# A change to a kernel

A Trainium2 kernel in raw Bass. Each change is traced through the code before it is run; then its result is given, and at the end why.

## The inputs

From the reference program:

~~~python
D_MODEL = 1024
BATCH = 1
SEQ = 512
DEPTH = 2
P_DIM = 256
D_FF = 2816
ML_HEADS = 4
ML_QK_DIM = 64
ML_V_DIM = 128
ML_CHUNK = 64
SW_Q_HEADS = 8
SW_KV_HEADS = 2
SW_HEAD_DIM = 64
WINDOW = 128
REL_BUCKETS = 32
REL_MAX_DIST = 128
EPS = 1e-6
ML_QK_W = ML_HEADS * ML_QK_DIM
ML_V_W = ML_HEADS * ML_V_DIM
SW_Q_W = SW_Q_HEADS * SW_HEAD_DIM
SW_KV_W = SW_KV_HEADS * SW_HEAD_DIM
SPLITS = (ML_QK_W, ML_QK_W, ML_V_W, ML_V_W, ML_HEADS, ML_HEADS, SW_Q_W, SW_KV_W, SW_KV_W, D_MODEL, D_MODEL)
D_IN = 2 * ML_QK_W + 2 * ML_V_W + 2 * ML_HEADS + SW_Q_W + 2 * SW_KV_W + 2 * D_MODEL
CHUNK = 128
D_MIX = D_MODEL
GMLP_HEADS = 4
GMLP_HEAD_DIM = 64
GMLP_W = GMLP_HEADS * GMLP_HEAD_DIM
SSD_HEADS = 6
SSD_HEAD_DIM = 64
SSD_W = SSD_HEADS * SSD_HEAD_DIM
SSD_GROUPS = 2
SSD_STATE = 64
SSD_CONV = 4
SSD_XBC = SSD_W + 2 * SSD_GROUPS * SSD_STATE
MLA_HEADS = 6
MLA_NOPE = 64
MLA_ROPE = 32
MLA_V = 64
MLA_W = MLA_HEADS * MLA_V
MLA_Q_RANK = 384
MLA_KV_RANK = 256
ROPE_BASE = 10000.0
def setup_inputs(seed=0):
    out = dict(first_inputs(seed))
    for name, value in second_inputs(seed + 1).items():
        if name != "x":
            out[name + "_2"] = value
    return out
def setup_inputs(seed=0):
    import zlib
    import numpy as np
    out = dict(_drawn_inputs(seed))
    spreads = {}
    factors = {'b_igate': 64.0,
     'q_norm': 6.9,
     'k_norm': 5.016,
     'sinks': 8.0,
     'ple_norm': 3.348,
     'norm_mix_g_2': 3.145,
     'gmlp_v_norm_g_2': 8.0,
     'gmlp_b_s_2': 8.0,
     'ssd_conv_b_2': 3.773,
     'ssd_norm_g_2': 18.49,
     'mla_q_norm_g_2': 8.0,
     'mla_kv_norm_g_2': 8.0,
     'norm_mlp_g_2': 2.956,
     'final_norm_g_2': 7.833,
     'ssd_d_2': 8.0}
    for name, (base, spread) in spreads.items():
        noise = np.random.default_rng([zlib.crc32(name.encode()), seed]).standard_normal(out[name].shape)
        drawn = base * np.exp(spread * noise) if base else spread * noise
        out[name] = __import__('jax').numpy.asarray(drawn.astype(out[name].dtype))
    for name, factor in factors.items():
        out[name] = (out[name] * factor).astype(out[name].dtype)
    return out
~~~

## The kernel

This version passes the check below. Parts that the changes do not touch are left out, as marked.

~~~python
from contextlib import ExitStack
import concourse.bass as bass
from concourse import mybir
F32 = mybir.dt.float32
F32R = mybir.dt.float32r
BF16 = mybir.dt.bfloat16
ALU = mybir.AluOpType
ACT = mybir.ActivationFunctionType
AX = mybir.AxisListType
P = 128
S = 512
D = 1024
KT = D // P
NT = S // P
EPS = 1e-6
# ... lines 16 to 19 left out
SW_H = 8
# ... lines 21 to 31 left out
MLA_H = 6
MLA_D = 96
# ... lines 34 to 36 left out
MLA_SCALE = 1.0 / float(MLA_D) ** 0.5
RAW_SLOTS = 2
SPLIT_SLOTS = 4
TILE_BANKS = 4
AHEAD = SPLIT_SLOTS - 1
SLAB = 1024
# ... lines 43 to 46 left out
S2_IN, S2_QB, S2_KVB, S2_OUT, S2_MLP = 0, 18, 21, 24, 32
T2_IN, T2_QB, T2_KVB, T2_OUT, T2_MLP = 0, 18, 24, 31, 39
# ... lines 49 to 51 left out
Q_MIX, Q_MLP, Q_CQ, Q_CKV, Q_SSD, Q_GV, Q_CB, Q_CW, R2 = 0, 8, 16, 19, 21, 24, 26, 31, 51
# ... lines 53 to 57 left out
class Block1:
    base_slab, slabs, base_tile, tiles = 0, B1_SLABS, 0, B1_TILES
    norms, base_norm = 4, 0
class Block2:
    base_slab, slabs = 2 * B1_SLABS, B2_SLABS
    base_tile, tiles = 2 * B1_TILES, B2_TILES
# ... lines 64 to 66 left out
def at(layer, per_layer, const, i=None, step=0):
    e = const if layer is None else layer * per_layer + const
    return e if i is None else e + i * step
def program(nc, a):
    ctx = ExitStack()
    with ctx:
# ... lines 73 to 81 left out
        def sem(name):
            return ctx.enter_context(nc.semaphore(name))
        par2 = place("par2", [P, R2])
        p2 = place("p2", [P, 2 * R2 + KT])
        first_gains = place("first_gains", [P, 5 * KT])
        small = place("small", [P, 64])
# ... lines 88 to 97 left out
        xh = place("xh", [P, KT, S], F32R)
        xl = place("xl", [P, KT, S], F32R)
        raw = [place(f"raw{n}", [P, SLAB]) for n in range(RAW_SLOTS)]
        wh = [place(f"wh{n}", [P, SLAB], F32R) for n in range(SPLIT_SLOTS)]
        wl = [place(f"wl{n}", [P, SLAB], F32R) for n in range(SPLIT_SLOTS)]
        tmp_all = place("tmp_all", [P, 4, S])
        tmp = [tmp_all[:, n, :] for n in range(4)]
        rstd = place("rstd", [P, S])
        acc = place("acc", [P, S])
        var = place("var", [P, S])
        const = place("const", [P, CONSTS])
        ones = place("ones", [P, P])
# ... lines 110 to 114 left out
        mask16 = place("mask16", [P, 2, P], BF16, offset=union)
# ... lines 116 to 121 left out
        bias = place("bias", [P, SW_H, 2 * P])
        rope = place("rope", [P, S], offset=bias_at)
        region = cursor[0]
        assert region % 2048 == 0
        def at_kb(name, kb, shape, dt=F32):
            return place(name, shape, dt, offset=region + int(kb * 1024))
# ... lines 128 to 150 left out
        gate = [at_kb(f"gate{n}", kb, [P, S])
                for n, kb in enumerate((80, 82, 84, 86, 44, 46, 48, 42, 58, 60, 62, 64, 66))] + tmp[0:3]
# ... lines 153 to 161 left out
        pth = at_kb("pth", 20, [P, 2, S], F32R)
        ptl = at_kb("ptl", 24, [P, 2, S], F32R)
        proj2 = at_kb("proj2", 0, [P, 18, S])
        q96 = at_kb("q96", 0, [MLA_D, MLA_H, S])
# ... lines 166 to 172 stand in the diff
        ckl = at_kb("ckl", 68, [P, 2, S], F32R)
        gv_sq = at_kb("gv_sq", 72, [P, 2, S])
        gv_tok = at_kb("gv_tok", 76, [P, NT, 2 * P])
        ws_t = at_kb("ws_t", 80, [P, 4, P])
# ... lines 177 to 179 left out
        sd_w = at_kb("sd_w", 77, [P, 1280])
        sd_p = at_kb("sd_p", 82, [P, 1280])
        y_sq = at_kb("y_sq", 77, [P, 3, S])
        c_sq = at_kb("c_sq", 14, [P, 5, S])
# ... lines 184 to 190 stand in the diff
        ident = const[:, C_IDENT:C_IDENT + P]
        dup = [const[:, c:c + P] for c in (C_DUP0, C_DUP1)]
        mask_qs = const[:, C_MQS:C_MQS + P]
        mask_sq = const[:, C_MSQ:C_MSQ + P]
        tri_st = const[:, C_TRI:C_TRI + P]
        bank = [ctx.enter_context(nc.psum_tensor(f"bank{n}", [P, S], F32)) for n in range(4)]
        mb = ctx.enter_context(nc.psum_tensor("mb", [P, 4, S], F32))
        B4, B5, B6, B7 = (mb[:, n, :] for n in range(4))
        scratch = nc.dram_tensor("toeplitz_rows", [SW_H, P, TOEP], F32, kind="Internal").ap()
        names = """split_done slab_used hi_ready tile_ready tile_evacuated setup_first setup_const setup_rows setup_rel
# ... lines 201 to 207 left out
            sig_done mixed_ready p_landed p_turned pt_split sg_done kr_landed
            gelu_done gv_squared gv_ss gv_inv gv_rs gv_normed gv_turned gv_copied ws_landed ws_turned ws_copied
            gm_psum gm_done conv_done conv_silu z_silu xs_turned xs_copied
# ... lines 211 to 217 stand in the diff
        q_landed = [sem(f"q_landed{n}") for n in range(RAW_SLOTS)]
        raw_landed = [sem(f"raw_landed{n}") for n in range(RAW_SLOTS)]
        s = type("Sems", (), sm)
        def tiles_out(B, L, t, i=None, step=0):
            return at(L, B.tiles, B.base_tile + t + 1 + TILE_BANKS, i, step)
        def tiles_in(B, L, t, i=None, step=0):
            return at(L, B.tiles, B.base_tile + t + 1, i, step)
# ... lines 225 to 230 left out
        def _(sp):
# ... lines 232 to 260 left out
            with sp.Fori(0, 2) as L:
# ... lines 262 to 264 left out
                sp.dma_start(bias[:], bass.AP(scratch.tensor, P - 1, [[TOEP - 1, P], [P * TOEP, SW_H], [1, 2 * P]]))\
                  .wait_op(s.tile_evacuated, need, "sem-ge").then_inc(s.toep_in, 16)
# ... lines 267 to 273 left out
                sp.dma_start(sinks_now[:], a["sinks"][bass.ds(L, 1), :].to_broadcast([P, SW_H])).then_inc(s.small_landed, 16)
# ... lines 275 to 289 left out
                for j in range(KT):
                    if j == 5:
                        need = sp.lower_val(tiles_out(Block1, L, T_FFN2 + 51))
                        sp.dma_start(p_tok[:], a["p"][bass.ds(L, 1), 0].rearrange("l (t p) c -> p (l t) c", p=P))\
                          .wait_op(s.tile_evacuated, need, "sem-ge").then_inc(s.p_landed, 16)
# ... lines 295 to 298 left out
            sp.dma_start(rope[:], a["rope_pack"]).then_inc(s.rope_landed, 16)
            with sp.Fori(0, 2) as L:
                B = Block2
                w_in = a["w_in_2"]
                def part(kt, c, c0, c1):
                    return lambda r: r[:, 0:kt * c].rearrange("p (k c) -> p k c", k=kt)[:, :, c0:c1]
                for u, tile in enumerate(ORDER2):
                    if u == 4:
                        need = sp.lower_val(at(L, B.tiles, B.base_tile + TILE_BANKS))
                        sp.dma_start(ws_raw[:], a["gmlp_w_s_2"][bass.ds(L, 1)].rearrange("l h t s -> t (l h) s"))\
                          .wait_op(s.tile_evacuated, need, "sem-ge").then_inc(s.ws_landed, 16)
# ... lines 310 to 383 left out
        def _(pe):
            def take_slab(B, L, n, i=None, step=0):
                pe.wait_ge(s.split_done, at(L, B.slabs, B.base_slab + n + 1 + RAW_SLOTS, i, step))
                return wh[n % SPLIT_SLOTS], wl[n % SPLIT_SLOTS]
            def open_tile(B, L, t, i=None, step=0):
                pe.wait_ge(s.tile_evacuated, at(L, B.tiles, B.base_tile + t + 1, i, step))
                return bank[(B.base_tile + t) % TILE_BANKS]
            def three(out, ah, al, bh, bl, first, last, new=False):
                one = pe.matmul(out, ah, bh, start=first, stop=False)
                if new:
                    one.then_inc(s.slab_used, 1)
                pe.matmul(out, ah, bl, start=False, stop=False)
                return pe.matmul(out, al, bh, start=False, stop=last)
            def unit(B, L, n, t, rh, rl, i=None, step=0, tstep=None, wait_k=None, width=P, kts=KT, c0=0, pitch=P,
                     new=True, inc=1, part_ready=s.xl_ready):
# ... lines 399 to 441 left out
            def turn(out, in_, k=P):
                if k == P:
                    return pe.transpose(out, in_, ident)
                return pe.matmul(out, in_, const[0:k, C_IDENT:C_IDENT + k], start=True, stop=True)
# ... lines 446 to 466 left out
            def ffn(L, k, n, t, wh_count):
# ... lines 468 to 471 left out
                for half in range(2):
                    n0, t0 = n + 2 * FT + half * (FT // 2), t + 2 * FT + 4 * half
                    def down(q, i=None):
# ... lines 475 to 478 left out
                        for kk_ in range(2):
                            kt = 2 * q + kk_ if i is None else i * 8 + (2 * q + kk_)
                            first, end = i is None and q == 0 and kk_ == 0, q == FT // 2 - 1 and kk_ == 1
                            for d in range(4):
# ... lines 483 to 486 left out
                                last = three(out, h[:, c:c + P], l[:, c:c + P], hh[:, kt, :], hl[:, kt, :], first, end,
                                             new=kk_ == 0 and d == 0)
# ... lines 489 to 496 left out
            def mlstm(L):
# ... lines 498 to 531 left out
                for h in range(ML_H):
# ... lines 533 to 544 left out
                    def values(j):
                        if j == 0 and h:
                            pe.wait_ge(s.num_sq, at(L, ML_H, h))
                        if j == 0 and not h:
                            pe.wait_ge(s.v_copied, at(L, 5, 4))
                        pe.wait_ge(s.p_ready, at(L, 16, 4 * h + j + 1))
                        o = ML_OFF[j]
                        pj = ml_p[:, o:o + S - j * P]
                        pe.matmul(B6[:, j * P:S], mv_tok[:, j, h * P:(h + 1) * P], pj, start=j == 0, stop=j == 3)
                        pe.matmul(B7[32 * h:32 * h + 32, j * P:S], ones[:, 0:32], pj, start=j == 0, stop=j == 3)\
                          .then_inc(s.pv_done, 1)
# ... lines 556 to 675 left out
            def ple(L):
# ... lines 677 to 688 left out
                for j in range(KT):
                    end = j == KT - 1
                    unit(Block1, L, S_PLE + 8 + j // 4, T_PLE + KT + j, pth, ptl, kts=2, c0=(j % 4) * P, pitch=S,
                         new=j % 4 == 0, inc=3 if end else 1)
# ... lines 693 to 705 left out
            def query_unit(L, h):
                unit(Block2, L, S2_QB + h // 2, T2_QB + h, cqh, cql, kts=3, c0=(h % 2) * P, pitch=2 * P,
                     new=h % 2 == 0)
# ... lines 709 to 743 left out
            def ssd(L):
# ... lines 745 to 758 left out
                def products(g):
                    for j in range(NT):
# ... lines 761 to 767 left out
                        pe.matmul(mb[:, 1 + j % 2, 0:S - j * P], conv[64 * g:64 * g + 64, 3, j * P:(j + 1) * P],
                                  conv[64 * g:64 * g + 64, 4, j * P:S], start=True, stop=True).then_inc(s.cb_ready, 1)
# ... lines 770 to 813 left out
            def mla(L):
# ... lines 815 to 822 left out
                last.then_inc(s.y_ss, 1)
# ... lines 824 to 826 left out
                pe.wait_ge(s.acc_made, at(L, 1, 1))
                for t in range(NT):
                    last = pe.matmul(B4[:, t:t + 1], tmp[2][64:65, t * P:(t + 1) * P], ones[64:65, 0:1], start=True, stop=True)
                last.then_inc(s.rk_psum, 1)
                def values(part):
                    n = S2_KVB + 1 + part
                    take_slab(B, L, n)
                    h, l = wh[n % SPLIT_SLOTS], wl[n % SPLIT_SLOTS]
                    for t in range(NT):
                        if part == 0:
                            open_tile(B, L, T2_KVB + 3 + t)
                        out = bank[(B.base_tile + T2_KVB + 3 + t) % TILE_BANKS][:, part * 192:part * 192 + 192]
                        for k in range(2):
                            c, tok = k * 192, slice(t * P, (t + 1) * P)
                            first = pe.matmul(out, ckh[:, k, tok], h[:, c:c + 192], start=k == 0, stop=False)
                            if t == 0 and k == 0:
                                first.then_inc(s.slab_used, 1)
                            pe.matmul(out, ckh[:, k, tok], l[:, c:c + 192], start=False, stop=False)
                            last = pe.matmul(out, ckl[:, k, tok], h[:, c:c + 192], start=False, stop=k == 1)
# ... lines 846 to 860 stand in the diff
                    if c >= TILE_BANKS:
                        pe.wait_ge(s.ae_ready, at(L, 24, c - TILE_BANKS + 1))
                    out = bank[c % TILE_BANKS]
                    pe.matmul(out[:, 0:(n + 1) * P], q96[:, h, n * P:(n + 1) * P], k96[:, h, 0:(n + 1) * P],
                              start=True, stop=False)
                    pe.matmul(out[:, n * P:(n + 1) * P], mask16[:, 0, :], mask16[:, 1, :], start=False, stop=True)\
# ... lines 867 to 904 stand in the diff
                    if half == 0:
                        first_units(B, L, n0, t0, 1)
                    with pe.Fori(1 - half, HALF2 // 4) as i:
                        for u in range(4):
                            unit(B, L, n0 + u, t0 + u, xh, xl, i, 4)
                    for dh in range(2):
                        n1, t1 = n0 + HALF2 + 8 * dh, t0 + HALF2 + 4 * dh
                        def down(q, i=None):
                            take_slab(B, L, n1 + q, i, 4)
                            h, l = wh[(n1 + q) % SPLIT_SLOTS], wl[(n1 + q) % SPLIT_SLOTS]
# ... lines 915 to 917 left out
                            for kk_ in range(2):
                                kt = 2 * q + kk_ if i is None else i * 8 + (2 * q + kk_)
                                first, end = i is None and q == 0 and kk_ == 0, q == 7 and kk_ == 1
                                for d in range(4):
# ... lines 922 to 925 left out
                                    last = three(out, h[:, c:c + P], l[:, c:c + P], hh[:, kt, :], hl[:, kt, :],
                                                 first, end, new=kk_ == 0 and d == 0)
                                    if end:
                                        last.then_inc(s.tile_ready, 2 if half and dh and d == 3 else 1)
# ... lines 930 to 941 left out
        def _(act):
            def round_hi(B, L, n, i=None, step=0):
# ... lines 944 to 952 left out
                act.activation(wh[n % SPLIT_SLOTS][:], raw[n % RAW_SLOTS][:], ACT.Copy).then_inc(s.hi_ready, 1)
            def ahead(B, L, n, count, i=None, step=0):
                for k in range(count):
                    if n + k + AHEAD < B.slabs:
                        round_hi(B, L, n + k + AHEAD, i, step)
            def square_half(B, L, k, half):
# ... lines 959 to 961 left out
                act.activation(tmp_all[:], x_sb[:, 4 * half:4 * half + 4, :], ACT.Square).then_inc(s.sq_ready, 1)
# ... lines 963 to 972 left out
            def ffn(L, k, n, t, silu0):
                norm(Block1, L, k, n)
                def pair(f, i=None):
                    act.wait_ge(s.tile_evacuated, tiles_out(Block1, L, t + 2 * f, i, 4))
                    act.activation(tmp[f % 2][:], tmp[f % 2][:], ACT.Silu).then_inc(s.silu_done, 1)
# ... lines 978 to 991 left out
            def mlstm(L):
                act.wait_ge(s.tile_evacuated, tiles_out(Block1, L, T_IN + 11))
# ... lines 994 to 1000 left out
                act.activation(e1[:], e2[:], ACT.Ln, bias=1.0).then_inc(s.log1p, 1)
                ahead(Block1, L, S_IN + 12, 3)
                act.wait_ge(s.ml_rows_done, at(L, 1, 1))
                act.activation(var[0:ML_H, :], ml_rows[7][:], ACT.Exp, scale=-1.0).then_inc(s.emt_done, 1)
                ahead(Block1, L, S_IN + 15, 1)
                def weights(h):
# ... lines 1007 to 1009 left out
                    for j in range(NT):
# ... lines 1011 to 1013 left out
                        last = act.activation(ml_w[:, o:o + P], neg_md[:, j * P:(j + 1) * P], ACT.Exp,
                                              bias=c_col[:, j, h:h + 1])
                        if j < NT - 1:
                            last = act.activation(ml_w[:, o + P:o + S - j * P], neg_m[:, (j + 1) * P:S], ACT.Exp,
                                                  bias=c_col[:, j, h:h + 1])
# ... lines 1019 to 1029 left out
            def swa(L):
# ... lines 1031 to 1042 left out
                for b in range(8):
# ... lines 1044 to 1046 left out
                    for i in range(SW_G):
                        act.activation(lg[:, b % 2, i, lo:2 * P], lg[:, b % 2, i, lo:2 * P], ACT.Exp,
                                       bias=small[:, 4 + i:5 + i], accum_out=small[:, 12 + i:13 + i])
# ... lines 1050 to 1063 left out
            def ple(L):
                norm(Block1, L, 3, S_PLE)
                for j in range(KT):
                    act.wait_ge(s.tile_evacuated, tiles_out(Block1, L, T_PLE + j))
# ... lines 1068 to 1093 left out
            def copy_x(j):
                act.activation(x_sb[:, j, :], x_banks[j], ACT.Copy).then_inc(s.setup_copied, 1)
# ... lines 1096 to 1123 left out
            def gmlp(L):
                for u in range(4):
                    act.wait_ge(s.tile_evacuated, tiles_out(Block2, L, T2_IN + u))
# ... lines 1127 to 1132 left out
                act.activation(tmp[1][:], tmp[0][:], ACT.Sqrt).then_inc(s.gv_rs, 1)
                ahead(Block2, L, S2_IN + 6, 4)
            def ssd(L):
                act.wait_ge(s.conv_done, at(L, 1, 1))
                act.activation(conv[:], conv[:], ACT.Silu).then_inc(s.conv_silu, 1)
# ... lines 1138 to 1144 left out
                act.activation(tmp[3][0:SSD_H, :], tmp[1][0:SSD_H, :], ACT.Ln, bias=1.0).then_inc(s.dt_log, 1)
                ahead(Block2, L, S2_IN + U_Z + 1, 1)
                def weights(h):
                    act.wait_ge(s.abc_copied, at(L, SSD_H, h + 1))
                    for j in range(NT):
# ... lines 1150 to 1152 left out
                        last = act.activation(sd_w[:, o:o + P], tmp[1][:, j * P:(j + 1) * P], ACT.Exp,
                                              bias=a_col[:, j, h:h + 1])
                        if j < NT - 1:
                            last = act.activation(sd_w[:, o + P:o + S - j * P], tmp[0][:, (j + 1) * P:S], ACT.Exp,
                                                  bias=a_col[:, j, h:h + 1])
# ... lines 1158 to 1160 left out
                act.wait_ge(s.tile_evacuated, tiles_out(Block2, L, T2_IN + U_Z + 2))
                act.activation(proj2[:, 4:7, :], proj2[:, 4:7, :], ACT.Silu).then_inc(s.z_silu, 1)
                for h in range(SSD_H):
                    if h < SSD_H - 1:
                        weights(h + 1)
                    if h == 3:
                        act.wait_ge(s.tile_evacuated, tiles_out(Block2, L, T2_IN + U_C + 4))
                        act.activation(c_sq[:], proj2[:, 13:18, :], ACT.Square).then_inc(s.c_squared, 1)
                    ahead(Block2, L, S2_IN + U_C + 1 + h, 1)
                    if h == 4:
                        act.wait_ge(s.c_inv, at(L, 1, 1))
                        act.activation(tmp[2][:], tmp[2][:], ACT.Sqrt).then_inc(s.c_rs, 1)
                act.wait_ge(s.c_bc, at(L, 1, 1))
                act.activation(var[:], B5, ACT.Copy).then_inc(s.c_scaled, 1)
            def mla(L):
                act.wait_ge(s.y_done, at(L, 3, 3))
                act.activation(y_sq[:], conv[:, 0:3, :], ACT.Square).then_inc(s.y_squared, 1)
                ahead(Block2, L, S2_QB + 2, 1)
                act.wait_ge(s.rot_done, at(L, 2, 1))
                act.activation(k96[64:MLA_D, :, :], k_rot[64:MLA_D, None, :].to_broadcast([32, MLA_H, S]), ACT.Copy)\
# ... lines 1181 to 1205 stand in the diff
                    act.wait_ge(s.am_ready, at(L, 24, c + 1))
                    if c >= 4:
# ... lines 1208 to 1217 stand in the diff
                for n in range(AHEAD):
                    round_hi(B, L, n)
                norm(B, L, 0, S2_IN)
# ... lines 1221 to 1223 left out
                ahead(B, L, S2_OUT, 8)
                square_half(B, L, 1, 0)
                norm(B, L, 1, S2_MLP)
                with act.Fori(1, 2 * FT2 // 4 - 2) as i:
                    ahead(B, L, S2_MLP, 4, i, 4)
                ahead(B, L, B2_SLABS - 8, 2)
                square_half(B, L, B.norms, 0)
                ahead(B, L, B2_SLABS - 6, 6)
            norm(Last, None, 0, None)
        @block.vector
        def _(dve):
            def split(hi, lo, src):
                dve.tensor_copy(hi, src)
                dve.drain()
                return dve.tensor_tensor(lo, src, hi.bitcast(F32), ALU.subtract)
# ... lines 1239 to 1242 left out
            def read_tile(B, L, t, out, scale, i=None, step=0, rows=(0, P), inc=1):
                dve.wait_ge(s.tile_ready, tiles_in(B, L, t, i, step))
                r0, r1 = rows
                return dve.tensor_tensor(out, bank[(B.base_tile + t) % TILE_BANKS][r0:r1, :], scale[r0:r1, :], ALU.mult)\
                          .then_inc(s.tile_evacuated, inc)
# ... lines 1248 to 1267 left out
            def norm(B, L, k, g):
# ... lines 1269 to 1277 left out
                invert(var[:], B4, 1.0 / D).then_inc(s.inv_var, 1)
# ... lines 1279 to 1281 left out
            def add_x(B, L, t, j, scale=1.0, inc=1):
                dve.wait_ge(s.tile_ready, tiles_in(B, L, t))
                dve.scalar_tensor_tensor(out=x_sb[:, j, :], in0=bank[(B.base_tile + t) % TILE_BANKS][:], scalar=scale,
                                         in1=x_sb[:, j, :], op0=ALU.mult, op1=ALU.add).then_inc(s.tile_evacuated, inc)
            dve.wait_ge(s.setup_t, 1)
            dve.tensor_copy(g_first, B7[:, 0:KT]).then_inc(s.setup_read, 1)
# ... lines 1288 to 1300 left out
            def ffn(L, k, g, g_next, t, silu0):
                norm(Block1, L, k, g)
                def pair(f, i=None):
# ... lines 1304 to 1311 left out
                    split(hh[:, j, :], hl[:, j, :], us[:]).then_inc(s.hidden_ready, 1)
# ... lines 1313 to 1319 left out
            def mlstm(L):
# ... lines 1321 to 1326 left out
                dve.tensor_scalar(fp[:], fp[:], b_gate_now[:, 1:2], None, ALU.add).then_inc(s.gate_pre, 1)
                for t in range(NT):
                    dve.wait_ge(s.v_turned, at(L, 5, t + 1))
                    dve.tensor_copy(mv_tok[:, t, :], mb[:, 2 + t % 2, :]).then_inc(s.v_copied, 1)
# ... lines 1331 to 1533 left out
            def gmlp(L):
# ... lines 1535 to 1539 left out
                invert(tmp[0][:], B4, 1.0 / (2 * P)).then_inc(s.gv_inv, 1)
                dve.wait_ge(s.ws_turned, at(L, 1, 1))
                dve.tensor_tensor(ws_t[:], B7.rearrange("p (h t) -> p h t", h=4),
                                  tri_st[:, None, :].to_broadcast([P, 4, P]), ALU.mult).then_inc(s.ws_copied, 1)
# ... lines 1544 to 1569 left out
            def ssd(L):
# ... lines 1571 to 1582 left out
                dve.tensor_tensor_scan(acc[0:SSD_H, :], ones[0:SSD_H, 0:1].to_broadcast([SSD_H, S]), tmp[0][0:SSD_H, :], 0.0,
                                       ALU.mult, ALU.add).then_inc(s.dt_rows_done, 1)
# ... lines 1585 to 1589 left out
                def products(g):
                    for j in range(NT):
                        o, w = ML_OFF[j], S - j * P
                        dve.wait_ge(s.cb_ready, at(L, 8, 4 * g + j + 1))
                        dve.tensor_copy(cb[:, o:o + w], mb[:, 1 + j % 2, 0:w]).then_inc(s.cb_copied, 1)
                def decays(h):
                    dve.wait_ge(s.abc_ready, at(L, SSD_H, h + 1))
                    dve.tensor_copy(tmp[0][:], B4)
                    dve.tensor_tensor(tmp[1][:].rearrange("p (t q) -> p t q", t=NT), B4.rearrange("p (t q) -> p t q", t=NT),
                                      mask_sq[:, None, :].to_broadcast([P, NT, P]), ALU.add).then_inc(s.abc_copied, 1)
# ... lines 1600 to 1611 left out
                for h in range(SSD_H):
# ... lines 1613 to 1629 left out
                    elif h == 4:
                        dve.wait_ge(s.c_ss, at(L, 1, 1))
                        dve.tensor_scalar(tmp[2][0:64, :], B5[0:64, :], 1.0 / 384, EPS, ALU.mult, ALU.add)
                        dve.tensor_scalar(tmp[2][64:P, :], B5[64:P, :], 1.0 / 256, EPS, ALU.mult, ALU.add)
                        dve.drain()
                        dve.reciprocal(tmp[2][:], tmp[2][:]).then_inc(s.c_inv, 1)
                        for k in range(2):
                            split(xh[:, k, :], xl[:, k, :], proj2[:, k, :])
                        dve.drain()
                    if h % 2:
# ... lines 1640 to 1642 left out
                        dve.scalar_tensor_tensor(out=conv[:, tile, :], in0=conv[:, tile, :], scalar=d_skip_now[:, tile:tile + 1],
                                                 in1=mb[:, 2 + tile % 2, :], op0=ALU.mult, op1=ALU.add)
                        dve.drain()
                        dve.tensor_tensor(conv[:, tile, :], proj2[:, 4 + tile, :], conv[:, tile, :], ALU.mult)\
                           .then_inc(s.y_done, 1)
            def mla(L):
# ... lines 1649 to 1655 stand in the diff
                    t, other = T2_QB + h, swapped[h % 2]
                    src = bank[(B.base_tile + t) % TILE_BANKS]
                    dve.wait_ge(s.tile_ready, tiles_in(B, L, t))
                    dve.tensor_tensor(other[rows, :], src[again, :], acc[again, :], ALU.mult)
                    dve.tensor_tensor(q96[:, h, :], src[0:MLA_D, :], acc[0:MLA_D, :], ALU.mult).then_inc(s.tile_evacuated, 1)
                    dve.drain()
                    dve.tensor_tensor(q96[rows, h, :], q96[rows, h, :], other[rows, :], ALU.add)
                for h in range(4):
                    query(h)
                dve.tensor_tensor(k_rot[rows, :], proj2[rows, 12, :], rope[rows, :], ALU.mult)
                dve.drain()
# ... lines 1667 to 1676 stand in the diff
                for i in range(3):
                    t = T2_KVB + i
                    src = bank[(B.base_tile + t) % TILE_BANKS]
                    dve.wait_ge(s.tile_ready, tiles_in(B, L, t))
# ... lines 1681 to 1730 stand in the diff
                dve.tensor_copy(par2[:], p2[:, bass.ds(L * R2, R2)])
                dve.drain()
                norm(B, L, 0, g_first)
# ... lines 1734 to 1736 left out
                for j in range(KT):
                    add_x(B, L, T2_OUT + j, j)
                first_half(B, L, 1, par2[:, Q_MLP:Q_MLP + KT])
                norm(B, L, 1, par2[:, Q_MLP:Q_MLP + KT])
                for half in range(2):
                    t0 = T2_MLP + half * (HALF2 + 8)
                    with dve.Fori(0, HALF2 // 4) as i:
                        for f in range(4):
                            ta, tb = tmp[f % 2], tmp[2 + f % 2]
# ... lines 1746 to 1750 left out
                            split(hh[:, j, :], hl[:, j, :], tb[:]).then_inc(s.hidden_ready, 1)
# ... lines 1752 to 1762 left out
            for c in range(2 * NT):
                t, side = c // 2, c % 2
                dve.wait_ge(s.fin_turned, c + 1)
                dve.tensor_copy(out_tok[:, t, side * S:(side + 1) * S], mb[:, c % 4, :]).then_inc(s.fin_copied, 1)
# ... lines 1767 to 1769 left out
def constants(np):
# ... lines 1771 to 1773 left out
    for half in range(2):
# ... lines 1775 to 1791 left out
    rope = np.ones((P, S), np.float32)
# ... lines 1793 to 1817 left out
~~~

## The check

Each version is built for the chip and then run in the instruction-level simulator with its race detector on. The run must end, and the outputs must be finite and agree with the reference within bounds. A version can fail by a data race, a semaphore race, a deadlock, NaN or inf, wrong values, a read of memory that it has not written, or a refusal by the build. The simulator fills memory that was never written with NaN and refuses most reads of bytes that still belong to an earlier tile.

## Change 1, to the kernel above

~~~diff
--- before.py
+++ after.py
@@ -166,7 +166,8 @@
         k96 = at_kb("k96", 12, [MLA_D, MLA_H, S])
         conv = at_kb("conv", 36, [P, 5, S])
         xs_tok = at_kb("xs_tok", 46, [P, NT, 384])
-        v_tok = at_kb("v_tok", 46, [P, NT, 384])
+        v_tok = at_kb("v_tok", 81, [P, NT, MLA_H, 65])
+        o_tok = at_kb("o_tok", 46, [P, NT, 384])
         cqh = at_kb("cqh", 52, [P, 3, S], F32R)
         cql = at_kb("cql", 58, [P, 3, S], F32R)
         ckh = at_kb("ckh", 64, [P, 2, S], F32R)
@@ -184,7 +185,7 @@
         k_rot = at_kb("k_rot", 26, [P, S])
         swapped = [at_kb(f"swapped{n}", 28 + 2 * n, [P, S]) for n in range(2)]
         prob = at_kb("prob", 60, [P, 4, S])
-        prob_t = [at_kb(f"prob_t{n}", kb, [P, NT, S]) for n, kb in ((0, 72), (1, 52))]
+        prob_t = at_kb("prob_t", 52, [P, 4, S])
         y_sb = at_kb("y_sb", 16, [P, KT, S])
         out_tok = at_kb("out_tok", 32, [P, NT, D])
         assert region + 88 * 1024 <= nc.sbuf_usable_end, (region + 88 * 1024, nc.sbuf_usable_end)
@@ -211,7 +212,7 @@
             dt_pre dt_log dt_rows_done dcol_turned dcol_copied cb_ready cb_copied abc_ready abc_copied sw_ready
             sp_ready y_psum y_done y_squared y_ss y_inv y_rs y_bc y_bc_read y_scaled y_rounded ssd_done
             c_squared c_ss c_inv c_rs c_bc c_scaled c_split rope_landed small_landed acc_made rk_psum rot_done
-            key_rows al_ready am_ready ae_ready ap_ready at_ready at_copied ao_ready ao_done
+            key_rows al_ready am_ready ae_ready at_ready at_copied ao_ready ao_scaled ot_ready ao_done
             fin_y fin_turned fin_copied stored""".split()
         sm = {n: sem(n) for n in names}
         x_landed = [sem(f"x_landed{t}") for t in range(NT)]
@@ -846,15 +847,14 @@
                         if part:
                             last.then_inc(s.tile_ready, 1)
                 values(0)
+                values(1)
                 pe.wait_ge(s.y_rs, at(L, 1, 1))
                 for g in range(2):
                     last = pe.matmul(mb[:, 2 + g, :], const[:, C_IDENT + 64 * g:C_IDENT + 64 * g + 1].to_broadcast([P, P]),
                                      tmp[0][:], start=True, stop=True)
                 last.then_inc(s.y_bc, 1)
-                values(1)
                 pe.wait_ge(s.rot_done, at(L, 2, 2))
                 pe.wait_ge(s.tile_evacuated, tiles_out(B, L, T2_KVB + 6))
-                pe.wait_ge(s.y_bc_read, at(L, 1, 1))
                 pe.wait_ge(s.key_rows, at(L, 1, 1))
                 def logits(c):
                     h, n = c // NT, c % NT
@@ -867,38 +867,70 @@
                       .then_inc(s.al_ready, 1)
                 def turned(c):
                     n = c % NT
-                    pe.wait_ge(s.ap_ready, at(L, 24, c + 1))
+                    pe.wait_ge(s.ae_ready, at(L, 24, c + 1))
                     if c >= 2:
                         pe.wait_ge(s.at_copied, at(L, 24, c - 1))
                     for j in range(n + 1):
                         last = turn(mb[:, c % 2, j * P:(j + 1) * P], prob[:, c % 4, j * P:(j + 1) * P])
                     last.then_inc(s.at_ready, 1)
-                def head_out(h):
-                    half = 64 * (h % 2)
-                    pe.wait_ge(s.at_copied, at(L, 24, 4 * h + 4))
-                    if h >= 2:
-                        pe.wait_ge(s.ao_done, at(L, MLA_H, h - 1))
-                    for j in range(NT):
-                        last = pe.matmul(mb[half:half + 64, 2 + h % 2, j * P:S], v_tok[:, j, h * 64:h * 64 + 64],
-                                         prob_t[h % 2][:, j, j * P:S], start=j == 0, stop=j == 3)
-                    last.then_inc(s.ao_ready, 1)
+                def weighted(c):
+                    h, n = c // NT, c % NT
+                    pe.wait_ge(s.at_copied, at(L, 24, c + 1))
+                    if c == 0:
+                        pe.wait_ge(s.y_bc_read, at(L, 1, 1))
+                    if n == 0 and h >= 2:
+                        pe.wait_ge(s.ao_scaled, at(L, MLA_H, h - 1))
+                    if n == 0 and h >= 3 and h % 2:
+                        pe.wait_ge(s.ao_done, at(L, 3, h // 2))
+                    for j in range(n + 1):
+                        last = pe.matmul(mb[:, 2 + h % 2, n * 65:(n + 1) * 65], prob_t[:, c % 4, j * P:(j + 1) * P],
+                                         v_tok[:, j, h, :], start=j == 0, stop=j == n)
+                    if n == NT - 1:
+                        last.then_inc(s.ao_ready, 1)
+                def pair_turned(i):
+                    pe.wait_ge(s.ao_scaled, at(L, MLA_H, 2 * i + 2))
+                    for t in range(NT):
+                        last = turn(mb[:, 3, t * P:(t + 1) * P], o_tok[:, t, i * P:(i + 1) * P])
+                    last.then_inc(s.ot_ready, 1)
+                blocks = NT * MLA_H
                 for c in range(3):
                     logits(c)
-                for c in range(NT * MLA_H):
-                    if c + 3 < NT * MLA_H:
+                for c in range(blocks):
+                    if c + 3 < blocks:
                         logits(c + 3)
                     turned(c)
-                    if c >= NT and c % NT == 0:
-                        head_out(c // NT - 1)
-                head_out(MLA_H - 1)
+                    if c:
+                        weighted(c - 1)
+                    if c in (11, 19):
+                        pair_turned(c // 8 - 1)
+                weighted(blocks - 1)
+                pe.wait_ge(s.ae_ready, at(L, 24, 24))
+                pe.wait_ge(s.ssd_done, at(L, 1, 1))
+                for part in range(2):
+                    if part:
+                        pe.wait_ge(s.ao_done, at(L, 3, 3))
+                    for u in range(4):
+                        n = S2_OUT + u
+                        if not part:
+                            take_slab(B, L, n)
+                            open_tile(B, L, T2_OUT + u)
+                        out = bank[(B.base_tile + T2_OUT + u) % TILE_BANKS][:]
+                        w, wlow = wh[n % SPLIT_SLOTS], wl[n % SPLIT_SLOTS]
+                        for kt in range(5, KT) if part else range(5):
+                            c = kt * P
+                            last = three(out, w[:, c:c + P], wlow[:, c:c + P], xh[:, kt, :], xl[:, kt, :], kt == 0,
+                                         kt == KT - 1, new=kt == 5 * part and (u > 0) == (part > 0))
+                        if part:
+                            last.then_inc(s.tile_ready, 1)
+                        elif u == 0:
+                            pair_turned(2)
             with pe.Fori(0, 2) as L:
                 B = Block2
                 first_units(B, L, S2_IN, T2_IN, 0)
                 gmlp(L)
                 ssd(L)
                 mla(L)
-                pe.wait_ge(s.ao_done, at(L, MLA_H, MLA_H))
-                for j in range(KT):
+                for j in range(4, KT):
                     unit(B, L, S2_OUT + j, T2_OUT + j, xh, xl)
                 for half in range(2):
                     n0, t0 = S2_MLP + half * 2 * HALF2, T2_MLP + half * (HALF2 + 8)
@@ -1181,25 +1213,20 @@
                    .then_inc(s.key_rows, 1)
                 act.wait_ge(s.y_inv, at(L, 1, 1))
                 act.activation(tmp[0][:], tmp[0][:], ACT.Sqrt).then_inc(s.y_rs, 1)
-                act.wait_ge(s.y_scaled, at(L, 1, 1))
-                act.activation(xh[:, 2:5, :], tmp_all[:, 1:4, :], ACT.Copy).then_inc(s.y_rounded, 1)
-                ahead(Block2, L, S2_KVB, 2)
-                ahead(Block2, L, S2_KVB + 2, 1)
                 act.wait_ge(s.rk_psum, at(L, 1, 1))
                 act.activation(small[:, 56:56 + NT], B4[:, 0:NT], ACT.Copy)
+                act.activation(v_tok[:, :, :, 64], ones[:, 0:NT * MLA_H].rearrange("p (t h) -> p t h", t=NT), ACT.Copy)
                 act.drain()
                 for t in range(NT):
                     n = T2_KVB + 3 + t
                     act.wait_ge(s.tile_ready, tiles_in(Block2, L, n))
-                    act.activation(v_tok[:, t, :], bank[(Block2.base_tile + n) % TILE_BANKS][:, 0:6 * 64], ACT.Copy,
-                                   scale=small[:, 56 + t:57 + t]).then_inc(s.tile_evacuated, 1)
+                    act.activation(v_tok[:, t, :, 0:64],
+                                   bank[(Block2.base_tile + n) % TILE_BANKS][:, 0:6 * 64].rearrange("p (h c) -> p h c", h=MLA_H),
+                                   ACT.Copy, scale=small[:, 56 + t:57 + t]).then_inc(s.tile_evacuated, 1)
                 def copied(c):
-                    h, n = c // NT, c % NT
+                    n = c % NT
                     act.wait_ge(s.at_ready, at(L, 24, c + 1))
-                    if n == 0 and h >= 2:
-                        act.wait_ge(s.ao_ready, at(L, MLA_H, h - 1))
-                    act.activation(prob_t[h % 2][:, 0:n + 1, n * P:(n + 1) * P],
-                                   mb[:, c % 2, 0:(n + 1) * P].rearrange("p (j q) -> p j q", j=n + 1), ACT.Copy)\
+                    act.activation(prob_t[:, c % 4, 0:(n + 1) * P], mb[:, c % 2, 0:(n + 1) * P], ACT.Copy)\
                        .then_inc(s.at_copied, 1)
                 for c in range(NT * MLA_H):
                     n = c % NT
@@ -1208,10 +1235,14 @@
                         act.wait_ge(s.at_ready, at(L, 24, c - 3))
                     w = (n + 1) * P
                     act.activation(prob[:, c % 4, 0:w], bank[c % TILE_BANKS][:, 0:w], ACT.Exp,
-                                   bias=small[:, 32 + n:33 + n], scale=MLA_SCALE,
-                                   accum_out=small[:, 36 + n:37 + n]).then_inc(s.ae_ready, 1)
+                                   bias=small[:, 32 + n:33 + n], scale=-1.0).then_inc(s.ae_ready, 1)
                     if c:
                         copied(c - 1)
+                    if c == 1:
+                        act.wait_ge(s.y_scaled, at(L, 1, 1))
+                        act.activation(xh[:, 2:5, :], tmp_all[:, 1:4, :], ACT.Copy).then_inc(s.y_rounded, 1)
+                    if c in (4, 5, 6):
+                        ahead(Block2, L, S2_KVB + c - 4, 1)
                 copied(NT * MLA_H - 1)
             with act.Fori(0, 2) as L:
                 B = Block2
@@ -1649,7 +1680,8 @@
                 B = Block2
                 dve.wait_ge(s.rope_landed, 16)
                 dve.wait_ge(s.c_bc, at(L, 1, 1))
-                dve.tensor_tensor(acc[:], B4, rope[:], ALU.mult).then_inc(s.acc_made, 1)
+                dve.scalar_tensor_tensor(out=acc[:], in0=B4, scalar=-MLA_SCALE, in1=rope[:], op0=ALU.mult, op1=ALU.mult)\
+                   .then_inc(s.acc_made, 1)
                 dve.drain()
                 rows, again = slice(64, MLA_D), slice(MLA_D, P)
                 def query(h):
@@ -1667,10 +1699,6 @@
                 dve.tensor_tensor(swapped[0][rows, :], proj2[again, 12, :], rope[again, :], ALU.mult)
                 dve.drain()
                 dve.tensor_tensor(k_rot[rows, :], k_rot[rows, :], swapped[0][rows, :], ALU.add).then_inc(s.rot_done, 1)
-                dve.wait_ge(s.y_ss, at(L, 1, 1))
-                dve.tensor_scalar(tmp[0][:], B7, 1.0 / 192, EPS, ALU.mult, ALU.add)
-                dve.drain()
-                dve.reciprocal(tmp[0][:], tmp[0][:]).then_inc(s.y_inv, 1)
                 for h in range(4, MLA_H):
                     query(h)
                 dve.wait_ge(s.c_scaled, at(L, 1, 1))
@@ -1681,50 +1709,57 @@
                     dve.tensor_tensor(k96[0:64, 2 * i, :], src[0:64, :], var[0:64, :], ALU.mult)
                     dve.tensor_tensor(k96[0:64, 2 * i + 1, :], src[64:P, :], var[64:P, :], ALU.mult)\
                        .then_inc(s.tile_evacuated, 1)
-                dve.wait_ge(s.y_bc, at(L, 1, 1))
-                for k, scale in ((0, B6), (2, B7), (1, tmp[0][:])):
-                    last = dve.scalar_tensor_tensor(out=tmp[1 + k][:], in0=conv[:, k, :], in1=scale, op0=ALU.mult,
-                                                    scalar=par2[:, Q_SSD + k:Q_SSD + k + 1], op1=ALU.mult)
-                    if k == 2:
-                        last.then_inc(s.y_bc_read, 1)
-                dve.drain().then_inc(s.y_scaled, 1)
                 dve.drain().then_inc(s.rot_done, 1)
-                dve.wait_ge(s.y_rounded, at(L, 1, 1))
-                dve.tensor_tensor(xl[:, 2:5, :], tmp_all[:, 1:4, :], xh[:, 2:5, :].bitcast(F32), ALU.subtract)\
-                   .then_inc(s.ssd_done, 1)
+                dve.wait_ge(s.y_ss, at(L, 1, 1))
+                dve.tensor_scalar(tmp[0][:], B7, 1.0 / 192, EPS, ALU.mult, ALU.add)
+                dve.drain()
+                dve.reciprocal(tmp[0][:], tmp[0][:]).then_inc(s.y_inv, 1)
                 def biggest(c):
                     n = c % NT
                     dve.wait_ge(s.al_ready, at(L, 24, c + 1))
-                    dve.tensor_reduce(small[:, 40 + n:41 + n], bank[c % TILE_BANKS][:, 0:(n + 1) * P], AX.X, ALU.max)
+                    dve.tensor_reduce(small[:, 32 + n:33 + n], bank[c % TILE_BANKS][:, 0:(n + 1) * P], AX.X, ALU.min)\
+                       .then_inc(s.am_ready, 1)
+                def scan_scaled():
+                    dve.wait_ge(s.y_bc, at(L, 1, 1))
+                    for k, scale in ((0, B6), (2, B7), (1, tmp[0][:])):
+                        last = dve.scalar_tensor_tensor(out=tmp[1 + k][:], in0=conv[:, k, :], in1=scale, op0=ALU.mult,
+                                                        scalar=par2[:, Q_SSD + k:Q_SSD + k + 1], op1=ALU.mult)
+                        if k == 2:
+                            last.then_inc(s.y_bc_read, 1)
+                    dve.drain().then_inc(s.y_scaled, 1)
+                def scan_split():
+                    dve.wait_ge(s.y_rounded, at(L, 1, 1))
+                    dve.tensor_tensor(xl[:, 2:5, :], tmp_all[:, 1:4, :], xh[:, 2:5, :].bitcast(F32), ALU.subtract)\
+                       .then_inc(s.ssd_done, 1)
+                def head_scaled(h):
+                    dve.wait_ge(s.ao_ready, at(L, MLA_H, h + 1))
+                    head = mb[:, 2 + h % 2, 0:NT * 65].rearrange("p (t c) -> p t c", t=NT)
+                    dve.reciprocal(small[:, 36:40], head[:, :, 64])
                     dve.drain()
-                    dve.tensor_scalar(small[:, 32 + n:33 + n], small[:, 40 + n:41 + n], -MLA_SCALE, None, ALU.mult)\
-                       .then_inc(s.am_ready, 1)
-                def normed(c):
-                    n = c % NT
-                    dve.wait_ge(s.ae_ready, at(L, 24, c + 1))
-                    dve.reciprocal(small[:, 44 + n:45 + n], small[:, 36 + n:37 + n])
-                    dve.drain()
-                    w = (n + 1) * P
-                    dve.tensor_scalar(prob[:, c % 4, 0:w], prob[:, c % 4, 0:w], small[:, 44 + n:45 + n], None, ALU.mult)\
-                       .then_inc(s.ap_ready, 1)
-                def head_split(h):
-                    half = 64 * (h % 2)
-                    dve.wait_ge(s.ao_ready, at(L, MLA_H, h + 1))
-                    split(xh[half:half + 64, 5 + h // 2, :], xl[half:half + 64, 5 + h // 2, :],
-                          mb[half:half + 64, 2 + h % 2, :]).then_inc(s.ao_done, 1)
+                    dve.tensor_tensor(o_tok[:, :, h * 64:h * 64 + 64], head[:, :, 0:64],
+                                      small[:, 36:40][:, :, None].to_broadcast([P, NT, 64]), ALU.mult).then_inc(s.ao_scaled, 1)
+                def pair_split(i):
+                    dve.wait_ge(s.ot_ready, at(L, 3, i + 1))
+                    split(xh[:, 5 + i, :], xl[:, 5 + i, :], mb[:, 3, :]).then_inc(s.ao_done, 1)
                 blocks = NT * MLA_H
                 biggest(0)
                 biggest(1)
                 for c in range(blocks):
                     if c + 2 < blocks:
                         biggest(c + 2)
-                    normed(c)
+                    if c == 0:
+                        scan_scaled()
+                    if c == 4:
+                        scan_split()
                     if c >= NT and c % NT == 1:
-                        head_split(c // NT - 1)
-                head_split(MLA_H - 1)
+                        head_scaled(c // NT - 1)
+                    if c in (12, 20):
+                        pair_split(c // 8 - 1)
+                head_scaled(MLA_H - 1)
+                pair_split(2)
             dve.wait_ge(s.setup_const, 2 * 16)
             dve.tensor_copy(mask16[:, 0, :], ident)
-            dve.tensor_copy(mask16[:, 1, :], mask_qs)
+            dve.tensor_scalar(mask16[:, 1, :], mask_qs, -1.0, None, ALU.mult)
             dve.drain()
             with dve.Fori(0, 2) as L:
                 B = Block2
~~~

### Trace

1. The diff in order.
- Buffers: `v_tok` moves to 81 KB as [P,4,6,65]; `o_tok` is new at 46 KB; `prob_t` becomes one four-slot buffer at 52 KB.
- Semaphores: `ap_ready` goes; `ao_scaled` and `ot_ready` arrive; `ao_done` counts 3 per layer.
- PE: `values(1)` comes before the `y_rs` wait; the `y_bc_read` wait moves into `weighted(0)`; `head_out` becomes `weighted` plus `pair_turned`; output tiles 0..3 are computed in two parts.
- ACT: a ones column in `v_tok`, Exp with `scale=-1.0` and no accumulator, scan rounding at c==1, slabs 24..26 rounded at c=4,5,6.
- DVE: negated `acc`, a min reduce, `y_inv` moved later, scan work inside the loop, `head_scaled`, `pair_split`, negated mask.

2. Space. `v_tok` is 4·6·65·4 = 6240 B, from 82944 to 89184; the asserted end is 88·1024 = 90112. It fits.
`o_tok` takes 46..52, `prob_t` 52..60 and `prob` 60..68, with no mutual overlap.

3. Who else holds 81..87.1? `y_sq` (77..83), `sd_w` (77..82), `sd_p` (82..87) and `ws_t` (80..82). Could ACT overwrite `y_sq` while PE sums it? ACT waits `s.rk_psum` before the ones write. PE issues that matmul after the one with `last.then_inc(s.y_ss, 1)`, and the Trainium skill's TensorE page says matmuls complete in program order. That also covers PE's earlier reads of `sd_p` and `ws_t`. Buffers in left-out lines 177-179 cannot be judged.
`prob_t` covers `cqh` and part of `cql`, whose query reads precede the logits on PE. `prob` covers `ckh`; both `values` calls now precede the logits too.

4. Does moving `y_inv` make a cycle? DVE reaches it after `tile_ready` for T2_KVB+0..2. PE's `values(0)` opens tiles 27..30, which need tiles 23..26 evacuated: query 5 and the three key tiles, all evacuated by DVE before `y_inv`. `values(1)` needs slab 23, rounded by `ahead(Block2, L, S2_QB + 2, 1)` (20+3) before ACT waits for `y_inv`. Then come `y_rs`, `y_bc`, ACT's V evacuation and the logits. No cycle.
B7 keeps the `y_ss` sum until DVE reads it, since PE overwrites it only after `y_rs`.

5. The scan work. DVE runs biggest(0..2), then waits `y_bc`, already issued ahead of the logits. PE at c=1 waits `y_bc_read`, raised by the k==2 operation after both B6 and B7 are read. Before that wait `turned` touches only mb banks 0 and 1. B4's `rk_psum` columns are read by ACT before `ae_ready` reaches 1, which `turned(0)` requires. `tmp[2]` row 64 is read by PE before `y_bc`, hence before the DVE overwrite. ACT at c==1 waits `y_scaled`; DVE at c==4 waits `y_rounded`. In between DVE needs logits up to 6, issued at PE c=3 after `ae_ready` 3, which ACT supplies once its c==1 work ends. This closes.

6. `prob_t` slot reuse has no direct wait. Can `copied(4)` overwrite slot 0 during `weighted(0)`? `copied(4)` waits `at_ready` 5, set by `turned(4)`. `weighted(0)` is issued at c=1, earlier on PE, and completion follows PE order. The same distance holds for `copied(23)` against `weighted(19)` at c=20. `prob` reuse rests on `at_ready` c-3, that is block c-4 turned.

7. `small[32+n]`: could `biggest(4)` replace the bias before Exp 0 reads it? `logits(4)` waits `ae_ready` 1, and `biggest(4)` waits `al_ready` 5. Ordered. Columns 36..39 are now DVE's own, with a drain between reciprocal and use.

8. Banks mb2/mb3. Head 0 uses bank 2 and head 1 bank 3. Head 2 waits `ao_scaled` 1.
`pair_turned(0)` at c=11 waits `ao_scaled` 2, raised at DVE c=9 from `weighted(7)` at PE c=8. DVE at c=12 first needs logits(14), issued at PE c=11 before the turn. Head 3 starts at PE c=13 waiting `ao_done` 1.
For pair 1, the turn at c=19 waits 4, the split is at DVE c=20 after logits(22), and head 5 at PE c=21 waits `ao_done` 2. The last pair waits `ao_scaled` 6. Every handoff has a wait and none is circular.
Each block's group n occupies columns 65n..65n+64, at most 260. `start` at j==0 clears bits, not data, and earlier groups in the bank are finished, so their data survives.

9. Values. `turned` gives [key, query], so `prob_t` as stationary times V yields [query, 65], column 64 being the sum because of the ones column. The reciprocal view [P,4] and operands [P,4,64] match. Turning `o_tok` columns 128i gives rows 64·(h%2) in tile 5+h//2, as before.
Is the sign complete? `acc` carries -MLA_SCALE into both direct and `other` query products; `k_rot` uses plain `rope`; the mask is negated. The minimum m is minus the true maximum, and exp(-x+m) is the right weight. The mask no longer passes through the scale, which only strengthens it. `scalar_tensor_tensor` reads one PSUM input, B4. `head_scaled` also has one PSUM input.

10. Output in parts. ACT rounds 24, 25, 26 at c=4,5,6, their slots last held 20, 21, 22, already consumed by PE. Slab 27 comes from `ahead(B, L, S2_OUT, 8)`.
Does `slab_used` at part 0, u=0 release slab 24 too soon? Increments sit on a slab's first matmul, so that one says slab 23 is finished, just what slab 27's slot needs with AHEAD=3. Part 1 increments at u=1,2,3, after slabs 24, 25, 26 have had their final reads: four in total. The wait inside `round_hi` is left out; this reading agrees with every printed increment.
PE needs slab 27 in part 0, u=3; ACT can round it after u=0 and awaits nothing in part 1.

11. Banks 0..3: `ae_ready` 24 means every Exp, hence every reduce, has read them. `open_tile` for 31..34 needs 27..30 evacuated, already done. The four open accumulations lie in four banks, and `pair_turned(2)` writes mb3. Inputs kt 0..1 come from the earlier split, 2..4 from `ssd_done`, 5..7 from `ao_done` 3. `tile_ready` rises once per tile in part 1, then units 4..7 follow in order, matching `add_x`.

12. Nothing traced fails. The riskiest access is the waitless overwrite of `prob_t[:, c % 4]`, closed by `act.wait_ge(s.at_ready, at(L, 24, c + 1))` with PE order; next is the early `slab_used`. The remaining doubt is in left-out lines. The forecast is a pass.

Verdict before the run: it passes the check (chance of passing: 87 in 100).

### Result

The version failed with a data race.

~~~text
RaceCondition: Single-core race (core 0)
WRITE(swapped0_164) without proper synchronization with prior op READ(swapped0_164) which is DVE instruction #1426, but this WRITE is only synchronized with DVE instructions through #1425.
Prior Instruction I-12657 : DVE TensorTensor out=[dt.float32@k_rot_163_set+32768:[[512, 32], [1, 512]]] in=[dt.float32@k_rot_163_set+32768:[[512, 32], [1, 512]], dt.float32@swapped0_164_set+32768:[[512, 32], [1, 512]]] op=AluOpType.add  update:S[rot_done]++1
Current Instruction I-12661 : DVE TensorTensor wait:S[tile_ready]>=R[DVE_tmp_12658] out=[dt.float32@swapped0_164_set+32768:[[512, 32], [1, 512]]] in=[dt.float32@bank2_set+49152:[[512, 32], [1, 512]], dt.float32@acc_74_set+49152:[[512, 32], [1, 512]]] op=AluOpType.mult 
Prior Instruction Traceback:
  File
~~~

## Trying a fix

The message pairs I-12657, DVE #1426, the `k_rot` add that reads `swapped[0][rows, :]`, with I-12661, query 4's write of `other[rows, :]`, ordered only through #1425. The change took the `y_inv` group, whose `dve.drain()` separated them, out of that gap; the `tile_ready` wait does not cover #1426. A drain must follow the add; placed there it leaves `rot_done` and the moved group alone.

`head_scaled` has the same slip. Head 4 runs at c=21 after `biggest(23)`, the last reduce. Head 5 waits `ao_ready` 6, whose chain through `at_copied` 24 and Exp 23 reaches back only to `biggest(23)`. PE has waited for `ao_scaled` 4, not 5. Head 5's reciprocal may thus overwrite `small[:, 36:40]` under head 4's multiply. A drain at the start of `head_scaled` orders this.

~~~diff
--- before.py
+++ after.py
@@ -1700,4 +1700,5 @@
                 dve.drain()
                 dve.tensor_tensor(k_rot[rows, :], k_rot[rows, :], swapped[0][rows, :], ALU.add).then_inc(s.rot_done, 1)
+                dve.drain()
                 for h in range(4, MLA_H):
                     query(h)
@@ -1733,4 +1734,5 @@
                        .then_inc(s.ssd_done, 1)
                 def head_scaled(h):
+                    dve.drain()
                     dve.wait_ge(s.ao_ready, at(L, MLA_H, h + 1))
                     head = mb[:, 2 + h % 2, 0:NT * 65].rearrange("p (t c) -> p t c", t=NT)
~~~

The first drain puts #1426 before query 4's write; the second puts each multiply before the next reciprocal on `small[:, 36:40]`. Neither changes a semaphore count or an address, and a drain waits only for earlier DVE work, so no cycle can arise. The remaining risk is a second fault hidden behind the first: in the reordered slab handoff, in the split output accumulation, or in left-out lines. A pass is likely. Chance of passing: 86 in 100.

The patched version passed the check.

The run confirms that the patched version passes the check; it was not run on a chip. The patch cures the fault and keeps the change whole. The drain after the `k_rot` add answers the reported race. The drain in `head_scaled` was not tested alone, so its need rests on the recount. Heads 1 to 4 were already ordered, and head 0 has no earlier head in its layer, so by the same recount only head 5 needs its drain; one `dve.drain()` before `head_scaled(MLA_H - 1)` would do.

## Why change 1 failed

The deciding rule comes from the message: the checker wants an earlier same-engine read covered by a drain or a wait chain before the overwrite. Before the change the `y_inv` block's drain covered the rotation, and `normed` drained in every block.

The Trainium skill's VectorE page gives measurements of stale same-engine reads after writes. The fault here is the other order, a write after a read, and the simulator's report alone does not show harm on a chip.

The trace in hindsight. Step 4 left out the deciding question. It checked that moving the `y_inv` block makes no cycle and that B7 keeps its sum, and both hold. It never listed the removed `dve.drain()` or compared the new neighbours. The diff shows the `k_rot` add directly above `for h in range(4, MLA_H)`, and `swapped[h % 2]` at h=4 names the buffer just read.

Step 7 stops short: "Columns 36..39 are now DVE's own, with a drain between reciprocal and use" checks the read after the write but not the next head's overwrite. Heads 0 to 3 are followed by a covering `am_ready` chain; head 4 is not. `pair_turned(2)` waits for `ao_scaled` 6, which comes after the overwrite. By this recount the second race stands in the failing version; no run showed it, since the first stopped the run. The patched version does not have it.

Step 3's list of what else holds 81..87.1 KB is short as well: the printed `gate` line places four buffers at 80, 82, 84 and 86 KB. The lines that use them are left out, and the run reported no fault there.

Step 12's "Nothing traced fails" falls with steps 4 and 7. The slab, slot and tile counts of steps 6, 8 and 10 recount correctly.

To carry over. When a block moves out from between two instructions of one engine, list its drains as well as its waits, and check whether the instructions that become neighbours reuse a buffer, read then write included. For a small scratch rewritten each trip, check the last trips too, where the increments that ordered earlier trips have stopped.
